# A change to a kernel

A Trainium2 kernel in Tile for eight cores. Each change is traced through the code before it is run; then its result is given, and at the end why.

## The inputs

From the reference program:

~~~python
D_MODEL = 1024
BATCH = 1
SEQ = 1024
DEPTH = 1
N_HEADS = 8
HEAD_DIM = 64
N_KV_HEADS = 2
GROUP = N_HEADS // N_KV_HEADS
ATTN_WIDTH = N_HEADS * HEAD_DIM
KV_WIDTH = 2 * N_KV_HEADS * HEAD_DIM
N_NSA_BRANCHES = 3
CMP_BLOCK = 32
CMP_STRIDE = 16
CMP_HIDDEN = 64
SEL_BLOCK = 64
SEL_TOP_N = 16
WINDOW = 512
Q_BLOCK = 128
POOL_GROUPS = 4
POOL_GROUP_DIM = 128
POOL_WIDTH = POOL_GROUPS * POOL_GROUP_DIM
POOL_WINDOWS = (2, 4, 8, 16)
N_MIXERS = 2
D_FF = 4 * D_MODEL
IN_WIDTH = ATTN_WIDTH + N_NSA_BRANCHES * KV_WIDTH + N_NSA_BRANCHES * N_HEADS + POOL_WIDTH + N_MIXERS * D_MODEL
EPS = 1e-6
NEG = -1e30
FORCE = 1e6
kernel_name = "nsa_pool_gated_hybrid"
_drawn_inputs = setup_float32
def setup_float32(seed: int = 0) -> dict:
    key = jax.random.key(0)
    ks = jax.random.split(key, 16)
    def nrm(k, shape, fan_in):
        return jax.random.normal(k, shape, jnp.float32) * (fan_in ** -0.5)
    def gain(k, shape):
        return 1.0 + 0.02 * jax.random.normal(k, shape, jnp.float32)
    return {
        "x": jax.random.normal(ks[0], (BATCH, SEQ, D_MODEL), jnp.float32),
        "norm1_g": gain(ks[1], (DEPTH, D_MODEL)),
        "w_in": nrm(ks[2], (DEPTH, D_MODEL, IN_WIDTH), D_MODEL),
        "cmp_pe": 0.02 * jax.random.normal(ks[3], (DEPTH, 2, CMP_BLOCK, HEAD_DIM), jnp.float32),
        "cmp_w1": nrm(ks[4], (DEPTH, 2, CMP_BLOCK, HEAD_DIM, CMP_HIDDEN), CMP_BLOCK * HEAD_DIM),
        "cmp_w2": nrm(ks[5], (DEPTH, 2, CMP_HIDDEN, HEAD_DIM), CMP_HIDDEN),
        "w_attn_proj": nrm(ks[6], (DEPTH, ATTN_WIDTH, D_MODEL), ATTN_WIDTH),
        "w_pool": nrm(ks[7], (DEPTH, POOL_GROUPS, POOL_GROUP_DIM, POOL_GROUP_DIM), POOL_GROUP_DIM),
        "pool_scale": gain(ks[8], (DEPTH, POOL_WIDTH)),
        "w_pool_proj": nrm(ks[9], (DEPTH, POOL_WIDTH, D_MODEL), POOL_WIDTH),
        "w_out": nrm(ks[10], (DEPTH, D_MODEL, D_MODEL), D_MODEL),
        "norm2_g": gain(ks[11], (DEPTH, D_MODEL)),
        "w_ff1": nrm(ks[12], (DEPTH, D_MODEL, D_FF), D_MODEL),
        "w_ff2": nrm(ks[13], (DEPTH, D_FF, D_MODEL), D_FF),
        "final_g": gain(ks[14], (D_MODEL,)),
    }
def setup_float32(seed=0):
    import zlib
    import numpy as np
    out = dict(_drawn_inputs(seed))
    spreads = {}
    factors = {'norm1_g': 4.742,
     'cmp_pe': 200.0,
     'pool_scale': 18.338,
     'norm2_g': 13.312,
     'final_g': 23.653}
    for name, (base, spread) in spreads.items():
        noise = np.random.default_rng([zlib.crc32(name.encode()), seed]).standard_normal(out[name].shape)
        drawn = base * np.exp(spread * noise) if base else spread * noise
        out[name] = __import__('jax').numpy.asarray(drawn.astype(out[name].dtype))
    for name, factor in factors.items():
        out[name] = (out[name] * factor).astype(out[name].dtype)
    return out
def setup_inputs():
    return {k: jnp.asarray(v).astype(jnp.bfloat16) for k, v in setup_float32(0).items()}
~~~

## The kernel

This version passes the check below. Parts that the changes do not touch are left out, as marked.

~~~python
from concourse import mybir
import concourse.bass as bass
from concourse.kernels.custom_comms.operand import DstId, remote_transfer
from concourse.libnrt import (
    TRN2_NUM_CORES_PER_NODE as NODE,
    PhysicalAddress,
    get_dma_mask_from_physical,
    logical_to_physical_core_id,
)
BF = mybir.dt.bfloat16
F32 = mybir.dt.float32
ALU = mybir.AluOpType
ACT = mybir.ActivationFunctionType
AX = mybir.AxisListType
ALL = [list(range(8))]
NEGM = -1e30
def input_shard_spec():
    return {"x": (None, ("core_a", "core_b", "hbm"), None)}
def kernel(tc, ins, outs):
# ... lines 20 to 23 left out
    from contextlib import ExitStack
    with ExitStack() as es:
        sb = es.enter_context(tc.sbuf_pool(name="sb", bufs=1))
        wp = es.enter_context(tc.sbuf_pool(name="wp", bufs=5))
        pb = es.enter_context(tc.psum_pool(name="pb", bufs=2))
        pm = es.enter_context(tc.psum_pool(name="pm", bufs=2))
        po = es.enter_context(tc.psum_pool(name="po", bufs=1))
        pf = es.enter_context(tc.psum_pool(name="pf", bufs=1))
        e1s = es.enter_context(ExitStack())
        e1 = e1s.enter_context(tc.sbuf_pool(name="e1", bufs=1))
        def big():
            return pb.tile([128, 1024], F32, name="big")
        def mm1(dt=F32):
            if dt == BF:
                return pm.tile([128, 1024], BF, name="mm1")
            return pm.tile([128, 512], F32, name="mm1")
        def one(pool, name, dt=F32):
            return pool.tile([128, 1024 if dt == BF else 512], dt, name=name)
        chain = []
        gate = []
        def sync_dep(inst, on, why):
            tc.add_manual_dep(inst.ins, on.ins.name,
                              mybir.DependencyInfo(mybir.DependencyClass.Sync, mybir.DependencyReason.DATA),
                              reason=why)
        def load(out, in_, depth=2):
            i = nc.sync.dma_start(out=out, in_=in_)
            if len(chain) >= depth:
                sync_dep(i, chain[-depth], "load pacing")
            if gate:
# ... lines 53 to 60 stand in the diff
        nc.scalar.activation(warm[:], zeros[:, 0:1], ACT.Tanh)
        x_sb = sb.tile([128, 1024], BF, name="x_sb")
        nc.sync.dma_start(out=x_sb[:], in_=x_d)
# ... lines 64 to 70 stand in the diff
        pe_sb = e1.tile([32, 2, 64], BF, name="pe_sb")
        nc.sync.dma_start(out=pe_sb[:], in_=ins["cmp_pe"][0].rearrange("b l d -> l b d"))
        wpi = sb.tile([128, 8, 512], BF, name="wpi")
# ... lines 74 to 148 stand in the diff
        nc.gpsimd.affine_select(out=tri[:], in_=zeros[:, 0:128], pattern=[[-1, 128]], compare_op=ALU.is_ge,
                                fill=NEGM, base=0, channel_multiplier=1)
        edg = sb.tile([128, 128], BF, name="edg")
        nc.gpsimd.affine_select(out=edg[:], in_=zeros[:, 0:128], pattern=[[1, 128]], compare_op=ALU.is_gt,
                                fill=NEGM, base=0, channel_multiplier=-1)
        dsel = sb.tile([128, 8], BF, name="dsel")
        nc.gpsimd.memset(dsel[:], 0.0)
        for b in range(2):
# ... lines 157 to 173 stand in the diff
                                 start=(k == 0), stop=(k == 7))
            return t[:, n * 128:(n + 1) * 128]
        def put(g, out, in_):
# ... lines 177 to 197 stand in the diff
                c = a * 256 + n * 128
# ... lines 199 to 253 stand in the diff
        peT = sb.tile([128, 32], BF, name="peT")
        t = one(pf, "fill", BF)
        nc.tensor.transpose(t[:, 0:32], pe_sb[:].rearrange("l b d -> l (b d)"), ident[0:32, 0:32])
        nc.vector.tensor_copy(peT[:], t[:, 0:32])
        t = one(po, "ops")
        for k in range(2):
            nc.tensor.matmul(t[0:64, k:k + 1], lhsT=cib[0:1, k, :], rhs=ones[0:1, 0:1], start=True, stop=True)
        nc.vector.tensor_copy(caug[:, 0:2], t[0:64, 0:2])
# ... lines 262 to 270 stand in the diff
        def u_proj():
            t = one(pf, "fill")
            for h in range(2):
                for k in range(h * 4, h * 4 + 4):
                    nc.tensor.matmul(t[:], lhsT=hT[:, k, :], rhs=wpi[:, k, :], start=(k == 0), stop=(k == 7))
                yield
            nc.vector.tensor_copy(u[:], t[:])
            with tc.collective(replica_groups=ALL, shared_outs=[uall[96:128]], sems=1) as cc:
                cc.remote_dma_broadcast_einops(uall[96:128], u[96:128], remote_sem=cc.sems[0],
                                               repeat="R p f -> S p R f")
                cc.wait_inc(cc.sems[0], 16, acquire=[uall[96:128]])
        def halo():
            t = one(pf, "fill")
# ... lines 284 to 286 left out
            nc.scalar.copy(uh[96:128, :], t[96:128, :])
# ... lines 288 to 294 left out
        for g, w in enumerate(WIN):
            nc.gpsimd.memset(bms[:, g, :], 1.0 / w)
            nc.gpsimd.memset(bm0[:, g, :], 1.0 / w)
            nc.gpsimd.tensor_copy(bm0[:, g, 0:w], rec[:, 0:w])
            for b_, n in ((bms, 128), (bm0, 16)):
                nc.gpsimd.affine_select(out=b_[:, g, :], in_=b_[:, g, :], pattern=[[1, n]],
                                        compare_op=ALU.is_ge, fill=0.0, base=0, channel_multiplier=-1)
                nc.gpsimd.affine_select(out=b_[:, g, :], in_=b_[:, g, :], pattern=[[-1, n]],
                                        compare_op=ALU.is_ge, fill=0.0, base=w - 1, channel_multiplier=1)
                nc.gpsimd.tensor_tensor(b_[:, g, :], b_[:, g, :], ident[:, 0:n], op=ALU.subtract)
# ... lines 305 to 315 stand in the diff
                                    self_[96:128, 0:8].unsqueeze(2).to_broadcast([32, 8, 32]), op=ALU.mult)
        wpl = sb.tile([128, 4, 128], BF, name="wpl")
        wpp = sb.tile([128, 4, 1024], BF, name="wpp")
        wap = sb.tile([128, 4, 1024], BF, name="wap")
        wmg = []
        for m in (1, 0):
            w = wp.tile([128, 8, 1024], BF, name="wbig")
# ... lines 323 to 325 left out
            wmg.append(w)
# ... lines 327 to 344 left out
        load(fg[:], ins["final_g"][:].unsqueeze(0).to_broadcast([128, 1024]))
        wf2 = [wp.tile([128, 8, 1024], BF, name="wbig") for _ in range(4)]
        for h in range(2):
            for m in range(4):
                for q in range(2):
                    load(wf2[m][:, q * 4:q * 4 + 4, h * 512:(h + 1) * 512],
                         f2v[:, m * 8 + q * 4:m * 8 + q * 4 + 4, h * 512:(h + 1) * 512])
        e1s.close()
        e2s = es.enter_context(ExitStack())
        e2 = e2s.enter_context(tc.sbuf_pool(name="e2", bufs=1, reuse_waits="tile"))
        Cf = C[:].rearrange("p r t -> p (r t)")
# ... lines 356 to 369 stand in the diff
                    p = slice(b * 64, b * 64 + 64)
                    nc.tensor.matmul(t[p, 0:63], lhsT=w1[p, l, :], rhs=Cf[p, l:l + 993:16], start=(l == 0),
# ... lines 372 to 395 stand in the diff
        def cmp_attn():
            S = big()
            for i in range(8):
                sl = S[:, i * 64:(i + 1) * 64]
                nc.tensor.matmul(sl, lhsT=QK[0:68, i, 0, :], rhs=KC[0:68, :], start=True, stop=False)
                nc.tensor.matmul(sl, lhsT=cmask[:, i * 128:(i + 1) * 128], rhs=ident[0:64, 0:64], start=False,
                                 stop=True)
            Sv = S[:, 0:512].rearrange("p (a b) -> p a b", a=8)
            mc = e2.tile([128, 8], F32, name="mc")
            nc.vector.tensor_reduce(mc[:], Sv, axis=AX.X, op=ALU.max)
            nc.vector.tensor_scalar(mc[:], mc[:], -1e20, None, op0=ALU.max)
            sc = e2.tile([128, 8, 64], F32, name="sc")
            nc.vector.tensor_tensor(sc[:], Sv, mc[:].unsqueeze(2).to_broadcast([128, 8, 64]), op=ALU.subtract)
            Pc = e2.tile([128, 512], BF, name="Pc")
            nc.scalar.activation(Pc[:], sc[:].rearrange("p a b -> p (a b)"), ACT.Exp)
            yield
            yield
            yield
            t = mm1(BF)
            for a in range(4):
                nc.tensor.transpose(t[:, a * 128:(a + 1) * 128], Pc[:, a * 128:(a + 1) * 128], ident[:])
            PcT = e2.tile([128, 4, 128], BF, name="PcT")
            nc.vector.tensor_copy(PcT[:].rearrange("p a b -> p (a b)"), t[:, 0:512])
            yield
            ob = [big()[:, 0:512].rearrange("p (a b) -> p a b", a=4) for _ in range(2)]
            for i in range(8):
                z = i % 2
                nc.tensor.matmul(ob[z][:, i // 2, 0:65], lhsT=PcT[z * 64:z * 64 + 64, i // 2, :],
                                 rhs=VC[z * 64:z * 64 + 64, :], start=True, stop=True)
            rc = e2.tile([128, 8], F32, name="rc")
            for z in range(2):
                nc.vector.tensor_scalar(rc[:, z::2], ob[z][:, :, 64], 1e-30, None, op0=ALU.max)
            nc.vector.reciprocal(rc[:], rc[:])
            nc.vector.tensor_tensor(rc[:], rc[:], N[:, :, 130], op=ALU.mult)
            for z in range(2):
                nc.vector.tensor_tensor(ocw[:, z::2, :], ob[z][:, :, 0:64],
                                        rc[:, z::2].unsqueeze(2).to_broadcast([128, 4, 64]), op=ALU.mult)
        def max_pass(hf):
            for jj in range(2):
                i = hf * 2 + jj
                for br in range(2):
                    k0 = 0 if br == 0 else max(0, i - 4)
                    S = big()
                    n = i + 1 - k0
                    for c0 in range(0, n, 4):
                        cn = min(4, n - c0)
                        last = c0 + cn == n
                        edge = br == 1 and c0 == 0 and i >= 4
                        nc.tensor.matmul(S[:, c0 * 128:(c0 + cn) * 128], lhsT=QK[0:KR, i, 0, :],
                                         rhs=QK[0:KR, k0 + c0:k0 + c0 + cn, 1 + br, :], start=True,
                                         stop=not (last or edge))
                        if last:
                            nc.tensor.matmul(S[:, (n - 1) * 128:n * 128], lhsT=ident[:], rhs=tri[:], start=False,
                                             stop=not edge)
                        if edge:
                            nc.tensor.matmul(S[:, 0:128], lhsT=ident[:], rhs=edg[:], start=False, stop=True)
                    nc.vector.tensor_reduce(mx[hf][:, br, i:i + 1], S[:, 0:n * 128], axis=AX.X, op=ALU.max)
                    yield
            nm = sb.tile([128, 16], BF, name=f"nm{hf}")
            nc.vector.tensor_scalar(nm[:], mx[hf][:].rearrange("p a b -> p (a b)"), -1e20, -1.0, op0=ALU.max,
                                    op1=ALU.mult)
            t = mm1(BF)
            nc.tensor.transpose(t[96:112, 0:128], nm[:], ident[:], tile_position=(0, 96))
            nc.vector.tensor_tensor(
                QK[96:112, hf * 2:hf * 2 + 2, 0, :],
                t[96:112, 0:128].unsqueeze(1).to_broadcast([16, 2, 128]),
                dsel[96:112, hf * 2:hf * 2 + 2].unsqueeze(2).to_broadcast([16, 2, 128]), op=ALU.mult)
            yield
        wsum = []
        last_pv = [None]
        def exp_pass(hf):
            q_lo = hf * 2
            got = []
            for br in range(2):
                segs = []
                for kt in range(0, q_lo + 2):
                    a = max(kt, q_lo)
                    b = q_lo + 1 if br == 0 else min(q_lo + 1, kt + 4)
                    if a <= b:
                        segs.append((kt, a, b + 1))
                banks = []
                for s in sorted(segs, key=lambda s: s[1] - s[2]):
                    for bk in banks:
                        if sum(z[2] - z[1] for z in bk) + s[2] - s[1] <= 4:
                            bk.append(s)
                            break
                    else:
                        banks.append([s])
                P = e2.tile([128, len(banks) * 512], BF, name=f"P{hf}{br}")
                where = {}
                for b0, bk in enumerate(banks):
                    S = mm1()
                    off = 0
                    for kt, a, b in bk:
                        n = (b - a) * 128
                        diag = a == kt
                        edge = br == 1 and b - 1 == kt + 4
                        nc.tensor.matmul(S[:, off:off + n], lhsT=QK[0:KR, kt, 1 + br, :],
                                         rhs=QK[0:KR, a:b, 0, :], start=True, stop=not (diag or edge))
                        if diag:
                            nc.tensor.matmul(S[:, off:off + 128], lhsT=tri[:], rhs=ident[:], start=False,
                                             stop=not edge)
                        if edge:
                            nc.tensor.matmul(S[:, off + n - 128:off + n], lhsT=edg[:], rhs=ident[:], start=False,
# ... lines 500 to 505 left out
                    yield
                got.append(where)
            ops = one(po, "ops")
            ov = ops[:, 0:260].rearrange("p (a b c) -> p a b c", a=2, b=2)
            for z in range(2):
                i = q_lo + z
                for br in range(2):
                    kts = sorted(kt for (kt, ii_) in got[br] if ii_ == i)
                    for n_, kt in enumerate(kts):
# ... lines 515 to 521 stand in the diff
            wt = e2.tile([128, 2, 2, 64], F32, name=f"wt{hf}")
            nc.vector.tensor_tensor(wt[:], ov[:, :, :, 0:64], rl[:].unsqueeze(3).to_broadcast([128, 2, 2, 64]),
                                    op=ALU.mult)
            nc.vector.tensor_tensor(wt[:, :, 0, :], wt[:, :, 0, :], wt[:, :, 1, :], op=ALU.add)
            wsum.append((q_lo, wt))
            last_pv[0] = pv
        def flush(eng=nc.vector):
            while wsum:
                q_lo, wt = wsum.pop(0)
                eng.tensor_tensor(o_all[:, q_lo:q_lo + 2, :], wt[:, :, 0, :], ocw[:, q_lo:q_lo + 2, :],
                                        op=ALU.add)
        th = sb.tile([128, 2, 8, 128], BF, name="th")
        def merge_gate(m, c4):
            t = one(pf, "fill")
            for c in range(4):
                for k in range(8):
                    nc.tensor.matmul(t[:, c * 128:(c + 1) * 128],
                                     lhsT=wmg[1 - m][:, k, (c4 * 4 + c) * 128:(c4 * 4 + c + 1) * 128],
                                     rhs=hT[:, k, :], start=(k == 0), stop=(k == 7))
                yield
            nc.scalar.activation(th[:, m, c4 * 4:c4 * 4 + 4, :].rearrange("p a b -> p (a b)"), t[:], ACT.Tanh,
                                 scale=0.5)
        bb = sb.tile([128, 8, 128], BF, name="bb")
        def pool_branch():
            halo()
            yield
            t = one(pf, "fill")
# ... lines 549 to 553 left out
            yield
            pT = sb.tile([128, 4, 128], BF, name="pT")
            nc.vector.tensor_copy(pT[:].rearrange("p a b -> p (a b)"), t[:])
            t = one(pf, "fill")
            for g in range(4):
                nc.tensor.matmul(t[:, g * 128:(g + 1) * 128], lhsT=wpl[:, g, :], rhs=pT[:, g, :], start=True, stop=True)
            yield
            yp = sb.tile([128, 4, 128], BF, name="yp")
            nc.vector.tensor_tensor(yp[:], t[:].rearrange("p (a b) -> p a b", a=4),
                                    gT[:, 16:20].unsqueeze(2).to_broadcast([128, 4, 128]), op=ALU.mult)
            for q in range(2):
                t = one(pf, "fill")
# ... lines 566 to 569 left out
                yield
                nc.vector.scalar_tensor_tensor(bb[:, q * 4:q * 4 + 4, :], th[:, 1, q * 4:q * 4 + 4, :], 1.0,
                                               t[:].rearrange("p (a b) -> p a b", a=4), op0=ALU.add, op1=ALU.mult)
        def run(*streams):
            streams = [iter(x) for x in streams]
            while streams:
                for x in list(streams):
                    if next(x, run) is run:
                        streams.remove(x)
        def some(x, n):
            for _ in range(n):
                if next(x, run) is run:
                    return
                yield
        def fillers():
            yield from u_proj()
            yield from merge_gate(1, 0)
            yield from merge_gate(1, 1)
            yield from pool_branch()
# ... lines 589 to 607 stand in the diff
            cc.wait_inc(cc.sems[0], 16, acquire=[om[:]])
# ... lines 609 to 615 stand in the diff
        omf = om[:].rearrange("p a b -> p (a b)")
        for g in range(4):
            nc.tensor.transpose(tv[:, g, :], omf[:, g * 128:(g + 1) * 128], ident[:])
        nc.vector.tensor_copy(oT[:], tv)
        yT = lt.tile([128, 8, 128], BF, name="yT")
        for q in range(2):
            t = mm1()
            tv = t[:].rearrange("p (a b) -> p a b", a=4)
            for c in range(4):
                for g in range(4):
                    nc.tensor.matmul(tv[:, c, :], lhsT=wap[:, g, (q * 4 + c) * 128:(q * 4 + c + 1) * 128],
                                     rhs=oT[:, g, :], start=(g == 0), stop=(g == 3))
            ya = lt.tile([128, 4, 128], BF, name=f"ya{q}")
            nc.vector.scalar_tensor_tensor(ya[:], th[:, 0, q * 4:q * 4 + 4, :], 1.0, tv, op0=ALU.add, op1=ALU.mult)
            nc.vector.tensor_tensor(yT[:, q * 4:q * 4 + 4, :], ya[:], bb[:, q * 4:q * 4 + 4, :], op=ALU.add)
        pc = ((0, 512), (512, 768), (768, 1024))
        xp = [one(po, "ops"), one(pf, "fill"), big()]
        for p, (c0, c1) in zip(xp, pc):
            nc.tensor.matmul(p[:, 0:c1 - c0], lhsT=two[:], rhs=x_sb[:, c0:c1], start=True, stop=False)
        for kh in range(2):
            for p, (c0, c1) in zip(xp, pc):
                for k in range(kh * 4, kh * 4 + 4):
                    nc.tensor.matmul(p[:, 0:c1 - c0], lhsT=yT[:, k, :], rhs=wo[:, k, c0:c1], start=False, stop=(k == 7))
        x2 = lt.tile([128, 1024], F32, name="x2")
        x2b = lt.tile([128, 1024], BF, name="x2b")
        for n, (p, (c0, c1)) in enumerate(zip(xp, pc)):
            if n == 1:
                nc.scalar.activation(x2b[:, c0:c1], p[:, 0:c1 - c0], ACT.Copy, scale=0.5)
            else:
                nc.vector.tensor_scalar(x2b[:, c0:c1], p[:, 0:c1 - c0], 0.5, None, op0=ALU.mult)
        h2T = lt.tile([128, 8, 128], BF, name="h2T")
        ta = mm1(BF)[:, 0:512].rearrange("p (a b) -> p a b", a=4)
        tb = [mm1(BF)[:, 0:256].rearrange("p (a b) -> p a b", a=2),
              pb.tile([128, 2048], BF, name="big")[:, 0:256].rearrange("p (a b) -> p a b", a=2)]
        for k in range(8):
            nc.tensor.transpose(ta[:, k, :] if k < 4 else tb[k // 2 - 2][:, k % 2, :], x2b[:, k * 128:(k + 1) * 128],
                                ident[:])
        nc.vector.tensor_tensor(h2T[:, 0:4, :], ta, gT[:, 8:12].unsqueeze(2).to_broadcast([128, 4, 128]), op=ALU.mult)
        for k in (4, 5):
            nc.scalar.activation(h2T[:, k, :], tb[0][:, k - 4, :], ACT.Copy, scale=gT[:, 8 + k:9 + k])
        nc.vector.tensor_tensor(h2T[:, 6:8, :], tb[1], gT[:, 14:16].unsqueeze(2).to_broadcast([128, 2, 128]),
                                op=ALU.mult)
        for p, (c0, c1) in zip(xp, pc):
            nc.scalar.activation(x2[:, c0:c1], p[:, 0:c1 - c0], ACT.Copy, scale=0.5)
        def sumsq(src, n, out, eng):
            sq = lt.tile([128, 512], BF, name="sqj")
            if eng is nc.scalar:
                nc.scalar.activation(sq[:, 0:n], src, ACT.Square, scale=1.0 / 32, accum_out=out)
            else:
                nc.vector.scalar_tensor_tensor(sq[:, 0:n], src, 1.0 / 1024, src, op0=ALU.mult, op1=ALU.mult,
                                               accum_out=out)
# ... lines 667 to 692 left out
        for n, (c0, c1) in enumerate(PC):
# ... lines 694 to 712 left out
        with tc.collective(replica_groups=ALL, shared_outs=[ev[:], evs[:]], sems=3) as cc:
            for arm in tc.SwitchCoreId([mybir.EngineType.Pool], n=NODE if nodes[0] == nodes[1] else 4 * NODE):
# ... lines 715 to 718 left out
                if r:
                    pa = PhysicalAddress.from_phys(phys[lg - r])
                    def to0(h, src, dst):
                        return remote_transfer(dst_ids=[DstId(rid=pa.rid, pnc=pa.pnc)], dma_engine_mask=masks[r],
                                               remote_sem=cc.sems[h].sem, src=src, dst=dst)
# ... lines 724 to 726 left out
                else:
                    n = sum(bin(m).count("1") for m in masks[1:])
                    cc.wait_entry_barrier(synchronizes=[ev[:], evs[:]])
                    for h, (c0, c1) in enumerate(PC):
                        cc.wait_inc(cc.sems[h], n * (2 if h == 2 else 1),
                                    acquire=[ev[:, 1:8, c0:c1]] + ([evs[:, 1:8]] if h == 2 else []))
        for h, (c0, c1) in enumerate(PC):
# ... lines 734 to 745 left out
~~~

## The check

Each version is built for the chip and then run in the instruction-level simulator with its race detector on. The run must end, and the outputs must be finite and agree with the reference within bounds. A version can fail by a data race, a semaphore race, a deadlock, NaN or inf, wrong values, a read of memory that it has not written, or a refusal by the build. The simulator fills memory that was never written with NaN and refuses most reads of bytes that still belong to an earlier tile. Tile gives a tile its slot at its first write; tiles of one tag take their slots in the order in which the code first writes them, while other ready work may be reordered; a deadlock over slots is found when the kernel is built. The race detector takes semaphore waits and drains, with what follows from them, as order. Queue order serves between TensorE's matmuls and transposes, except in the row-tile case below; on another engine it does not order a compute instruction's write after an earlier compute instruction's read, whatever the distance. It also counts as data races, when nothing orders them, two engines on one PSUM bank and 32-partition quadrant, reads included; two matmuls from different row tiles of one tiling mode into one bank and quadrant; and two Pool instructions in which different Q7 cores both read or both write the same 16 partitions, the cores being counted from each operand's start partition. A wait on an engine's compute instruction covers its earlier compute instructions. Most reads of SBUF or PSUM bytes last written under another tensor's name are refused, padding included.

## Change 1, to the kernel above

~~~diff
--- before.py
+++ after.py
@@ -53,8 +53,9 @@
                 sync_dep(i, gate.pop(), "exchange first")
             chain.append(i)
             return i
-        pool_order = ExitStack()
-        pool_order.enter_context(tc.manual_schedule(engines={mybir.EngineType.Pool, mybir.EngineType.PE}))
+        order = ExitStack()
+        order.enter_context(tc.manual_schedule(engines={
+            mybir.EngineType.Pool, mybir.EngineType.PE, mybir.EngineType.DVE, mybir.EngineType.Activation}))
         zeros = sb.tile([128, 512], BF, name="zeros")
         nc.vector.memset(zeros[:], 0.0)
         warm = sb.tile([128, 1], F32, name="warm")
@@ -64,7 +65,7 @@
         gv = e1.tile([20, 128], BF, name="gv")
         nc.sync.dma_start(out=gv[0:8, :], in_=ins["norm1_g"][0].rearrange("(a b) -> a b", b=128))
         wa = e1.tile([128, 8, 1304], BF, name="wa")
-        for c0, c1 in ((512, 768), (768, 1152), (0, 256), (256, 512), (1152, 1304)):
+        for c0, c1 in ((768, 1152), (0, 256), (256, 512), (512, 768), (1152, 1304)):
             load(wa[:, :, c0:c1], w_in_d[:, :, c0:c1], depth=9)
         nc.sync.dma_start(out=gv[8:16, :], in_=ins["norm2_g"][0].rearrange("(a b) -> a b", b=128))
         nc.sync.dma_start(out=gv[16:20, :], in_=ins["pool_scale"][0].rearrange("(a b) -> a b", b=128))
@@ -74,75 +75,88 @@
         w1 = sb.tile([128, 32, 64], BF, name="w1")
         w2 = sb.tile([128, 64], BF, name="w2")
         w1v = ins["cmp_w1"][0].rearrange("b l d h -> b d l h")
-        wt_ps = mm1()
-        for _ in range(14):
-            nc.tensor.matmul(wt_ps[:], lhsT=zeros[:, 0:128], rhs=zeros[:], start=True, stop=True)
+        def keep_warm(n):
+            t = big()
+            for _ in range(n):
+                nc.tensor.matmul(t[:, 0:512], lhsT=zeros[:, 0:128], rhs=zeros[:], start=True, stop=True)
+        keep_warm(4)
         ident = sb.tile([128, 128], BF, name="ident")
         ones = sb.tile([128, 128], BF, name="ones")
         mhalf = sb.tile([128, 1], F32, name="mhalf")
-        nc.gpsimd.memset(mhalf[:], -0.5)
-        nc.gpsimd.memset(ones[:], 1.0)
-        nc.gpsimd.affine_select(out=ident[:], in_=ones[:], pattern=[[-1, 128]], compare_op=ALU.is_equal,
-                                fill=0.0, base=0, channel_multiplier=1)
-        gT = sb.tile([128, 20], F32, name="gT")
-        t = mm1(BF)
-        nc.tensor.transpose(t[:, 0:8], gv[0:8, :], ident[0:8, 0:8])
-        nc.vector.tensor_copy(gT[:, 0:8], t[:, 0:8])
-        def rms_rstd(src, name, pool):
-            sq = pool.tile([128, 1024], BF, name="sq_junk")
-            ss = pool.tile([128, 2], F32, name=f"ss_{name}")
-            nc.scalar.activation(sq[:, 0:512], src[:, 0:512], ACT.Square, scale=1.0 / 32, accum_out=ss[:, 0:1])
-            nc.vector.scalar_tensor_tensor(sq[:, 512:1024], src[:, 512:1024], 1.0 / 1024, src[:, 512:1024],
-                                           op0=ALU.mult, op1=ALU.mult, accum_out=ss[:, 1:2])
-            r = pool.tile([128, 1], F32, name=f"rs_{name}")
-            nc.vector.tensor_scalar(r[:], ss[:, 0:1], ss[:, 1:2], 1e-6, op0=ALU.add, op1=ALU.add)
-            nc.gpsimd.tensor_tensor(r[:], r[:], mhalf[:], op=ALU.pow)
-            return r
-        def norm_T(src, gcol, name, pool, hpool):
-            r = rms_rstd(src, name, pool)
-            xs = pool.tile([128, 1024], BF, name=f"xs_{name}")
-            nc.vector.tensor_scalar(xs[:], src, r[:], None, op0=ALU.mult)
-            hT = hpool.tile([128, 8, 128], BF, name=f"hT_{name}")
-            ta = mm1(BF)[:, 0:640].rearrange("p (a b) -> p a b", a=5)
-            tb = mm1(BF)[:, 0:384].rearrange("p (a b) -> p a b", a=3)
-            for k in range(8):
-                nc.tensor.transpose(ta[:, k, :] if k < 5 else tb[:, k - 5, :], xs[:, k * 128:(k + 1) * 128], ident[:])
-            nc.vector.tensor_tensor(hT[:, 0:5, :], ta, gT[:, gcol:gcol + 5].unsqueeze(2).to_broadcast([128, 5, 128]),
-                                    op=ALU.mult)
-            for k in range(5, 8):
-                nc.scalar.activation(hT[:, k, :], tb[:, k - 5, :], ACT.Copy, scale=gT[:, gcol + k:gcol + k + 1])
-            return hT
-        Nsend = e1.tile([128, 8, 144], BF, name="Nsend")
-        QK = sb.tile([128, 8, 3, 128], BF, name="QK")
-        KC = sb.tile([128, 64], BF, name="KC")
         ii = e1.tile([128, 8, 2], F32, name="ii")
         aug = e1.tile([128, 3, 8, 64], BF, name="aug")
         ci = e1.tile([1, 2, 64], F32, name="ci")
+        cib = e1.tile([1, 2, 64], BF, name="cib")
         caug = e1.tile([64, 64], BF, name="caug")
-        zc = e1.tile([64, 1024], BF, name="zc")
+        QKt = sb.tile([128, 8, 400], BF, name="QKt")
+        QK = QKt[:, :, 0:384].rearrange("p r (a b) -> p r a b", a=3)
+        KC = sb.tile([128, 64], BF, name="KC")
+        Tsend = e1.tile([64, 8, 400], BF, name="Tsend")
+        Ts = Tsend[:, :, 0:384].rearrange("p r (a b) -> p r a b", a=3)
+        Csend = e1.tile([128, 8, 128], BF, name="Csend")
+        Nsend = e1.tile([128, 8, 134], BF, name="Nsend")
+        C = sb.tile([128, 8, 128], BF, name="C")
+        N = sb.tile([128, 8, 134], BF, name="N")
         nc.vector.memset(aug[:], 0.0)
-        nc.vector.memset(QK[64:128, :, 0, :], 0.0)
-        nc.vector.memset(zc[:], 0.0)
+        nc.gpsimd.memset(ones[:], 1.0)
         nc.gpsimd.iota(ii[:, :, 0], pattern=[[128, 8]], base=0, channel_multiplier=0,
                        allow_small_or_imprecise_dtypes=True)
         nc.gpsimd.iota(ii[:, :, 1], pattern=[[0, 8]], base=0, channel_multiplier=1,
                        allow_small_or_imprecise_dtypes=True)
+        nc.gpsimd.affine_select(out=ident[:], in_=ones[:], pattern=[[-1, 128]], compare_op=ALU.is_equal,
+                                fill=0.0, base=0, channel_multiplier=1)
+        nc.vector.tensor_scalar(aug[:, 0, :, 2:4], ii[:], -1.0, None, op0=ALU.mult)
+        nc.vector.tensor_copy(aug[:, 1, :, 0:2], ii[:])
+        nc.vector.tensor_copy(aug[:, 2, :, 0:2], ii[:])
+        nc.vector.memset(aug[:, 0, :, 0:2], 1.0)
+        for k in (1, 2):
+            nc.vector.memset(aug[:, k, :, 2:4], 1.0)
+            nc.vector.memset(aug[:, k, :, 32 + 8 * (k - 1):40 + 8 * (k - 1)], 1.0)
+        nc.gpsimd.memset(mhalf[:], -0.5)
+        nc.gpsimd.memset(Tsend[:, :, 384:400], 0.0)
+        for s in range(8):
+            nc.gpsimd.memset(Tsend[:, s, 384:385], 2.0 ** -(s + 1))
+            c = 384 + s if s else 393
+            nc.gpsimd.memset(Tsend[:, s, c:c + 1], 1.0)
+        augT = []
+        for k in range(3):
+            t = one(po, "ops", BF) if k == 2 else mm1(BF)
+            tv = t[:].rearrange("p (a b) -> p a b", a=8)
+            for j in range(8):
+                nc.tensor.transpose(tv[64:128, j, :], aug[:, k, j, :], ident[:])
+            augT.append(tv)
+        gT = sb.tile([128, 20], F32, name="gT")
+        sq = e1.tile([128, 1024], BF, name="sq_junk")
+        ss = e1.tile([128, 2], F32, name="ss_n1")
+        nc.scalar.activation(sq[:, 0:512], x_sb[:, 0:512], ACT.Square, scale=1.0 / 32, accum_out=ss[:, 0:1])
+        nc.vector.scalar_tensor_tensor(sq[:, 512:1024], x_sb[:, 512:1024], 1.0 / 1024, x_sb[:, 512:1024],
+                                       op0=ALU.mult, op1=ALU.mult, accum_out=ss[:, 1:2])
+        rs1 = e1.tile([128, 1], F32, name="rs_n1")
+        nc.vector.tensor_scalar(rs1[:], ss[:, 0:1], ss[:, 1:2], 1e-6, op0=ALU.add, op1=ALU.add)
+        nc.gpsimd.tensor_tensor(rs1[:], rs1[:], mhalf[:], op=ALU.pow)
+        nc.scalar.copy(QK[64:128, :, 2, :], augT[2][64:128])
+        nc.vector.tensor_copy(QK[64:128, :, 0, :], augT[0][64:128])
+        xs = e1.tile([128, 1024], BF, name="xs_n1")
+        nc.vector.tensor_scalar(xs[:], x_sb[:], rs1[:], None, op0=ALU.mult)
+        hT = sb.tile([128, 8, 128], BF, name="hT_n1")
+        tg = mm1(BF)
+        nc.tensor.transpose(tg[:, 0:8], gv[0:8, :], ident[0:8, 0:8])
+        keep_warm(1)
+        ta = pb.tile([128, 2048], BF, name="big")[:, 0:640].rearrange("p (a b) -> p a b", a=5)
+        tb = one(pf, "fill", BF)[:, 0:384].rearrange("p (a b) -> p a b", a=3)
+        for k in range(8):
+            nc.tensor.transpose(ta[:, k, :] if k < 5 else tb[:, k - 5, :], xs[:, k * 128:(k + 1) * 128], ident[:])
+        nc.vector.tensor_copy(gT[:, 0:8], tg[:, 0:8])
+        nc.vector.tensor_tensor(hT[:, 0:5, :], ta, gT[:, 0:5].unsqueeze(2).to_broadcast([128, 5, 128]), op=ALU.mult)
+        for k in range(5, 8):
+            nc.scalar.activation(hT[:, k, :], tb[:, k - 5, :], ACT.Copy, scale=gT[:, k:k + 1])
+        nc.vector.tensor_copy(QK[64:128, :, 1, :], augT[1][64:128])
         nc.gpsimd.memset(Nsend[:], 1.0)
-        for s in range(8):
-            nc.gpsimd.memset(Nsend[:, s, 133:134], 2.0 ** -(s + 1))
-        nc.gpsimd.memset(Nsend[:, :, 134:144], 0.0)
-        for s in range(8):
-            c = 133 + s if s else 142
-            nc.gpsimd.memset(Nsend[:, s, c:c + 1], 1.0)
-        nc.gpsimd.memset(aug[:, 0, :, 0:2], 1.0)
-        for k in (1, 2):
-            nc.gpsimd.memset(aug[:, k, :, 2:4], 1.0)
-            nc.gpsimd.memset(aug[:, k, :, 32 + 8 * (k - 1):40 + 8 * (k - 1)], 1.0)
-        hT = norm_T(x_sb[:], 0, "n1", e1, sb)
         nc.gpsimd.iota(ci[:, 0, :], pattern=[[128, 8], [0, 8]], base=0, channel_multiplier=0,
                        allow_small_or_imprecise_dtypes=True)
         nc.gpsimd.iota(ci[:, 1, :], pattern=[[0, 8], [16, 8]], base=31, channel_multiplier=0,
                        allow_small_or_imprecise_dtypes=True)
+        nc.gpsimd.tensor_copy(cib[:], ci[:])
         nc.gpsimd.memset(caug[:], 0.0)
         nc.gpsimd.memset(caug[:, 2:4], 1.0)
         tri = sb.tile([128, 128], BF, name="tri")
@@ -157,17 +171,14 @@
             nc.gpsimd.affine_select(out=dsel[96:112, :], in_=dsel[96:112, :], pattern=[[-1, 8]],
                                     compare_op=ALU.not_equal, fill=1.0, base=-8 * b, channel_multiplier=1)
         cmask = sb.tile([64, 1024], BF, name="cmask")
-        nc.gpsimd.affine_select(out=cmask[:], in_=zc[:], pattern=[[1, 1024]], compare_op=ALU.is_ge,
-                                fill=NEGM, base=-31, channel_multiplier=-16)
+        for b in range(2):
+            nc.gpsimd.affine_select(out=cmask[:, b * 512:(b + 1) * 512], in_=zeros[0:64, :], pattern=[[1, 512]],
+                                    compare_op=ALU.is_ge, fill=NEGM, base=512 * b - 31, channel_multiplier=-16)
         VC = sb.tile([128, 65], BF, name="VC")
         nc.gpsimd.memset(VC[:, 64:65], 1.0)
         mx = [sb.tile([128, 2, 8], F32, name=f"mx{i}") for i in range(4)]
         for i in range(4):
             nc.gpsimd.memset(mx[i][:], 0.0)
-        two = sb.tile([128, 128], BF, name="two")
-        nc.gpsimd.tensor_scalar(two[:], ident[:], 2.0, None, op0=ALU.mult)
-        Tsend = e1.tile([64, 8, 3, 128], BF, name="Tsend")
-        Csend = e1.tile([128, 8, 128], BF, name="Csend")
         def proj_T(t, n, cols):
             for k in range(8):
                 nc.tensor.matmul(t[:, n * 128:(n + 1) * 128], lhsT=cols(k), rhs=hT[:, k, :],
@@ -177,21 +188,26 @@
             return (nc.scalar.copy if g else nc.vector.tensor_copy)(out, in_)
         def cols(c):
             return lambda k: wa[:, k, c:c + 128]
-        Cc = e1.tile([128, 2, 128], BF, name="Cc")
-        for half in range(2):
-            t = proj_T(one(po, "ops") if half else one(pf, "fill"), 0, cols(512 + 128 * half))
+        gth = e1.tile([128, 24], F32, name="gth")
+        def proj_V(br):
+            t = one(po, "ops") if br else one(pf, "fill")
+            c, n = ((896, 128), (1152, 152))[br]
+            for k in range(8):
+                nc.tensor.matmul(t[:, 0:n], lhsT=hT[:, k, :], rhs=wa[:, k, c:c + n], start=(k == 0), stop=(k == 7))
+            if br:
+                nc.scalar.activation(gth[:], t[:, 128:152], ACT.Tanh, scale=0.5)
             for g in range(2):
-                put(half, Cc[half * 64:half * 64 + 64, g, :], t[g * 64:g * 64 + 64])
-        for g in range(2):
-            nc.vector.tensor_copy(Csend[:, 4 * g:4 * g + 4, :], Cc[:, g, :].unsqueeze(1).to_broadcast([128, 4, 128]))
+                put(br and not g, Nsend[:, 4 * g:4 * g + 4, br * 65:br * 65 + 64],
+                    t[:, g * 64:(g + 1) * 64].unsqueeze(1).to_broadcast([128, 4, 64]))
         Kc = e1.tile([64, 2, 2, 128], BF, name="Kc")
         for br in range(2):
             t = proj_T(mm1(), 0, cols(768 + 256 * br))
             for g in range(2):
                 put(br, Kc[:, g, br, :], t[g * 64:g * 64 + 64])
         for g in range(2):
-            lastK = nc.vector.tensor_copy(Tsend[:, 4 * g:4 * g + 4, 1:3, :],
+            nc.vector.tensor_copy(Ts[:, 4 * g:4 * g + 4, 1:3, :],
                                   Kc[:, g, :, :].unsqueeze(1).to_broadcast([64, 4, 2, 128]))
+        proj_V(0)
         for a in range(2):
             t = big()
             for n in range(2):
@@ -199,55 +215,36 @@
                 proj_T(t, n, cols(c))
             tv = t[:, 0:256].rearrange("p (a b) -> p a b", a=2)
             for z in range(2):
-                dst = Tsend[:, 4 * a + z:4 * a + 4:2, 0, :]
-                if a:
-                    nc.scalar.activation(dst, tv[z * 64:z * 64 + 64], ACT.Copy, scale=0.125)
+                dst = Ts[:, 4 * a + z:4 * a + 4:2, 0, :]
+                if z:
+                    lastT = nc.scalar.activation(dst, tv[z * 64:z * 64 + 64], ACT.Copy, scale=0.125)
                 else:
                     nc.vector.tensor_scalar(dst, tv[z * 64:z * 64 + 64], 0.125, None, op0=ALU.mult)
-        gth = e1.tile([128, 24], F32, name="gth")
-        for br in range(2):
-            t = one(po, "ops") if br else one(pf, "fill")
-            c, n = ((896, 128), (1152, 152))[br]
-            for k in range(8):
-                nc.tensor.matmul(t[:, 0:n], lhsT=hT[:, k, :], rhs=wa[:, k, c:c + n], start=(k == 0), stop=(k == 7))
-            if br:
-                nc.scalar.activation(gth[:], t[:, 128:152], ACT.Tanh, scale=0.5)
+        Cc = e1.tile([128, 2, 128], BF, name="Cc")
+        for half in range(2):
+            t = proj_T(mm1(), 0, cols(512 + 128 * half))
             for g in range(2):
-                lastN = put(br, Nsend[:, 4 * g:4 * g + 4, br * 65:br * 65 + 64],
-                            t[:, g * 64:(g + 1) * 64].unsqueeze(1).to_broadcast([128, 4, 64]))
+                put(half, Cc[half * 64:half * 64 + 64, g, :], t[g * 64:g * 64 + 64])
+        for g in range(2):
+            lastC = nc.vector.tensor_copy(Csend[:, 4 * g:4 * g + 4, :], Cc[:, g, :].unsqueeze(1).to_broadcast([128, 4, 128]))
+        proj_V(1)
         lastN = nc.vector.tensor_scalar(Nsend[:, :, 130:133], gth[:].rearrange("p (h b) -> p h b", b=3), 0.5, 0.5,
                                         op0=ALU.mult, op1=ALU.add)
-        C = sb.tile([128, 8, 128], BF, name="C")
-        N = sb.tile([128, 8, 144], BF, name="N")
-        with tc.collective(replica_groups=ALL, shared_outs=[QK[0:64], C[:], N[:]], sems=3) as cc:
+        with tc.collective(replica_groups=ALL, shared_outs=[QKt[0:64], C[:], N[:]], sems=3) as cc:
             pat = "R p S f -> S p R f"
+            cc.remote_dma_broadcast_einops(QKt[0:64], Tsend[:], remote_sem=cc.sems[2], rearrange=pat)
             cc.remote_dma_broadcast_einops(C[:], Csend[:], remote_sem=cc.sems[0], rearrange=pat)
-            cc.remote_dma_broadcast_einops(QK[0:64].rearrange("p r a b -> p r (a b)"),
-                                           Tsend[:].rearrange("p r a b -> p r (a b)"),
-                                           remote_sem=cc.sems[2], rearrange=pat)
             cc.remote_dma_broadcast_einops(N[:], Nsend[:], remote_sem=cc.sems[1], rearrange=pat)
+            cc.wait_inc(cc.sems[2], 16, acquire=[QKt[0:64]])
             cc.wait_inc(cc.sems[0], 16, acquire=[C[:]])
-            cc.wait_inc(cc.sems[2], 16, acquire=[QK[0:64]])
             cc.wait_inc(cc.sems[1], 16, acquire=[N[:]])
-        gate.append(lastK)
+        gate.append(lastC)
         load(w1[0:64, :, :], w1v[0], depth=9)
         gate.append(lastN)
         load(w1[64:128, :, :], w1v[1], depth=9)
         load(w2[:], ins["cmp_w2"][0].rearrange("b h e -> (b h) e"), depth=9)
         for q in range(2):
             load(wpi[:, q * 4:q * 4 + 4, :], w_in_d[:, q * 4:q * 4 + 4, 1304:1816], depth=3)
-        statq = sb.tile([128, 8, 128], BF, name="statq")
-        nc.vector.tensor_scalar(aug[:, 0, :, 2:4], ii[:], -1.0, None, op0=ALU.mult)
-        for k in (1, 2):
-            nc.vector.tensor_copy(aug[:, k, :, 0:2], ii[:])
-        for k in range(3):
-            t = mm1(BF)
-            tv = t[:].rearrange("p (a b) -> p a b", a=8)
-            for j in range(8):
-                nc.tensor.transpose(tv[64:128, j, :], aug[:, k, j, :], ident[:])
-            put(k == 2, statq[64:128, :, :] if k == 0 else QK[64:128, :, k, :], tv[64:128])
-        cib = e1.tile([1, 2, 64], BF, name="cib")
-        nc.vector.tensor_copy(cib[:], ci[:])
         t = one(pf, "fill", BF)
         nc.tensor.transpose(t[:, 0:20], gv[:], ident[0:20, 0:20])
         nc.vector.tensor_copy(gT[:, 8:20], t[:, 8:20])
@@ -262,9 +259,7 @@
         t = one(po, "ops", BF)
         nc.tensor.transpose(t[64:128, 0:64], caug[:], ident[0:64, 0:64])
         nc.vector.tensor_copy(KC[64:128, :], t[64:128, 0:64])
-        wt_ps = big()
-        for _ in range(8):
-            nc.tensor.matmul(wt_ps[:, 0:512], lhsT=zeros[:, 0:128], rhs=zeros[:], start=True, stop=True)
+        keep_warm(2)
         u = sb.tile([128, 512], BF, name="u")
         uall = sb.tile([128, 8, 512], BF, name="uall")
         uh = sb.tile([128, 512], BF, name="uh")
@@ -305,11 +300,14 @@
             nc.gpsimd.memset(bhs[96:128, g, :], 1.0 / w)
             nc.gpsimd.affine_select(out=bhs[96:128, g, :], in_=bhs[96:128, g, :], pattern=[[-1, 128]],
                                     compare_op=ALU.is_ge, fill=0.0, base=w - 1 - 32, channel_multiplier=1)
+        two = sb.tile([128, 128], BF, name="two")
+        nc.gpsimd.tensor_scalar(two[:], ident[:], 2.0, None, op0=ALU.mult)
         nc.gpsimd.tensor_tensor(bm0[:], bm0[:], bms[:, :, 0:16], op=ALU.subtract)
         self_ = sb.tile([128, 9], F32, name="self_")
         sel = sb.tile([128, 8, 32], BF, name="sel")
         def select():
-            nc.vector.tensor_copy(self_[:], N[:, 0, 134:143])
+            for b in range(2):
+                nc.vector.tensor_copy(self_[b * 64:b * 64 + 64, :], QKt[0:64, 0, 385:394])
             nc.vector.scalar_tensor_tensor(bms[:, :, 0:16], bm0[:], self_[:, 8:9], bms[:, :, 0:16], op0=ALU.mult,
                                            op1=ALU.add)
             nc.vector.tensor_tensor(sel[96:128], ident[96:128, 96:128].unsqueeze(1).to_broadcast([32, 8, 32]),
@@ -356,14 +354,13 @@
         hg = e2.tile([128, 64], BF, name="hg")
         nc.vector.memset(hg[:, 63:64], 0.0)
         peb = sb.tile([128, 1], F32, name="peb")
-        def pe_bias():
+        def compress():
             t = one(po, "ops")
             for b in range(2):
                 p = slice(b * 64, b * 64 + 64)
                 for l in range(32):
                     nc.tensor.matmul(t[p, 64:65], lhsT=w1[p, l, :], rhs=peT[p, l:l + 1], start=(l == 0), stop=(l == 31))
             nc.vector.tensor_copy(peb[:], t[:, 64:65])
-        def compress_mm():
             t = one(po, "ops")
             for l in range(32):
                 for b in range(2):
@@ -372,24 +369,26 @@
                                      stop=(l == 31))
             hx = e2.tile([128, 64], F32, name="hx")
             nc.scalar.activation(hx[:, 0:63], t[:, 0:63], ACT.Identity, bias=peb[:])
+            yield
             h2_ = e2.tile([128, 64], F32, name="h2_")
             nc.vector.tensor_tensor(h2_[:, 0:63], hx[:, 0:63], hx[:, 0:63], op=ALU.mult)
             nc.vector.tensor_scalar(h2_[:, 0:63], h2_[:, 0:63], 0.044715, 1.0, op0=ALU.mult, op1=ALU.add)
             nc.vector.tensor_tensor(h2_[:, 0:63], h2_[:, 0:63], hx[:, 0:63], op=ALU.mult)
             nc.scalar.activation(h2_[:, 0:63], h2_[:, 0:63], ACT.Tanh, scale=0.7978845608028654)
+            yield
             nc.vector.scalar_tensor_tensor(hg[:, 0:63], h2_[:, 0:63], 1.0, hx[:, 0:63], op0=ALU.add, op1=ALU.mult)
-        def compress_out():
+            yield
             t = one(po, "ops")
             nc.tensor.matmul(t[0:64, 0:64], lhsT=w2[0:64, :], rhs=hg[0:64, :], start=True, stop=True)
-            nc.vector.tensor_scalar(KC[0:64, :], t[0:64, 0:64], 0.5, None, op0=ALU.mult)
-            t = one(po, "ops")
             for z in range(2):
-                nc.tensor.matmul(t[z * 64:z * 64 + 64, 0:64], lhsT=hg[64:128, :], rhs=w2[64:128, :], start=True,
+                nc.tensor.matmul(t[z * 64:z * 64 + 64, 64:128], lhsT=hg[64:128, :], rhs=w2[64:128, :], start=True,
                                  stop=True)
-            nc.vector.tensor_scalar(VC[:, 0:64], t[:, 0:64], 0.5, None, op0=ALU.mult)
+            nc.scalar.activation(KC[0:64, :], t[0:64, 0:64], ACT.Copy, scale=0.5)
+            nc.scalar.activation(VC[:, 0:64], t[:, 64:128], ACT.Copy, scale=0.5)
+            yield
         slope = sb.tile([128, 1], F32, name="slope")
-        nc.vector.tensor_copy(slope[64:68, :], N[64:68, 0, 133:134])
-        nc.vector.tensor_scalar(QK[64:68, :, 0, :], statq[64:68], slope[64:68, :], None, op0=ALU.mult)
+        nc.vector.tensor_copy(slope[64:68, :], QKt[0:4, 0, 384:385])
+        nc.vector.tensor_scalar(QK[64:68, :, 0, :], QK[64:68, :, 0, :], slope[64:68, :], None, op0=ALU.mult)
         KR = 128
         o_all = sb.tile([128, 8, 64], BF, name="o_all")
         ocw = e2.tile([128, 8, 64], F32, name="ocw")
@@ -515,7 +514,6 @@
                         pv = nc.tensor.matmul(ov[:, z, br, :], lhsT=got[br][(kt, i)],
                                               rhs=N[:, kt, br * 65:br * 65 + 65], start=(n_ == 0),
                                               stop=(n_ == len(kts) - 1))
-                    yield
             rl = e2.tile([128, 2, 2], F32, name=f"rl{hf}")
             nc.vector.reciprocal(rl[:], ov[:, :, :, 64])
             nc.vector.tensor_tensor(rl[:], rl[:], N[:, q_lo:q_lo + 2, 131:133], op=ALU.mult)
@@ -589,19 +587,17 @@
             yield from merge_gate(0, 0)
             yield from merge_gate(0, 1)
         fill = fillers()
-        m0 = max_pass(0)
-        run(some(m0, 4))
-        pe_bias()
-        compress_mm()
-        run(m0)
-        run(max_pass(1), exp_pass(0), some(fill, 3))
-        compress_out()
+        m = [max_pass(q) for q in range(4)]
+        run(some(m[0], 4))
+        run(some(m[1], 2))
+        run(m[0])
+        run(m[1], exp_pass(0))
         select()
-        run(max_pass(2), exp_pass(1), some(fill, 2))
-        run(max_pass(3), exp_pass(2), cmp_attn(), some(fill, 6))
+        run(m[2], exp_pass(1), compress())
+        run(m[3], exp_pass(2), cmp_attn(), some(fill, 3))
         flush()
-        run(exp_pass(3), some(fill, 6))
-        flush(nc.vector)
+        run(exp_pass(3))
+        flush()
         om = sb.tile([128, 8, 64], BF, name="om")
         with tc.collective(replica_groups=ALL, shared_outs=[om[:]], sems=1) as cc:
             cc.remote_dma_broadcast_einops(om[:], o_all[:], remote_sem=cc.sems[0], rearrange="R p S f -> S p R f")
@@ -609,7 +605,7 @@
         e2s.close()
         lt = es.enter_context(tc.sbuf_pool(name="lt", bufs=1, reuse_waits="tile"))
         run(fill)
-        pool_order.close()
+        order.close()
         oT = lt.tile([128, 4, 128], BF, name="oT")
         t = mm1(BF)
         tv = t[:, 0:512].rearrange("p (a b) -> p a b", a=4)
~~~

### Trace

1. The diff in order.
 - `order` replaces `pool_order` and adds DVE and Activation to the manual schedule.
 - The `wa` loads change order.
 - `keep_warm(n)` writes zeros products into `big` tiles.
 - The norm is inlined: `rs1`, `xs`, `hT`, with tags `mm1`, `big` and `fill`.
 - `aug` and its transposes move up, into `mm1`, `mm1` and `ops`.
 - `QKt` [128,8,400] contains `QK`; `Tsend` is [64,8,400]; `Nsend` and `N` shrink to 134 columns. Slope and selector flags move from `N` to `QKt` columns 384:394.
 - `cmask` is built in halves from `zeros`; `two` moves down; `zc` and `statq` go.
 - `proj_V` is split out, `Cc` comes later, and the gates become `lastC` and `lastN`. The collective's order becomes sems 2, 0, 1.
 - `compress` becomes one generator, and its KC and VC products share one `ops` tile.
 - A `yield` leaves `exp_pass`; the streams at the end are rearranged.

2. Can a fixed order on four engines deadlock over slots at the start? `mm1` has two slots: `augT[0]` takes slot 0, `augT[1]` slot 1, and `tg` needs slot 0 again. `nc.vector.tensor_copy(QK[64:128, :, 0, :], augT[0][64:128])` is written before `tg`. The `Kc` tiles br=0 and br=1 need the slots freed by the `gT[:, 0:8]` copy and by the copy of `augT[1]`, both earlier. In `big`, `keep_warm(4)`, `keep_warm(1)` and `ta` alternate, and the first is finished before `ta`. `ops` with `augT[2]` is freed by `nc.scalar.copy` before `proj_V(1)`. `fill` with `tb` is freed by the three activations before `proj_V(0)`. Each wait points backwards in program order.

3. Do the new `aug` rows give the old values? `aug` is zeroed, columns 0:2 of plane 0 are 1 and 2:4 are -`ii`; planes 1 and 2 get `ii`, ones, and ones at 32:40 or 40:48. Transposed, they fill all of `QK[64:128]` in its three planes, with zeros at rows 96:112 of plane 0. The slope is applied later by `QK[64:68, :, 0, :]` times `slope[64:68, :]` in place. The operand and the scalar both start at partition 64, and the factor is a power of two. This equals the old `statq` product.

4. Do the flags arrive at the right place? The pattern "R p S f -> S p R f" gives core S the value `Tsend[:, S, :]` of core 0 in `QKt[0:64, 0]`. Column 384 is `2.0 ** -(s + 1)`. For s=1 the one is at 385, for s=4 at 388, for s=7 at 391, and for s=0 at 393. `QKt[0:64, 0, 385:394]` gives nine columns with indices 0, 3, 6 and 8, as the old 134:143 did from core 0 upward. Both halves of `self_` are written, and `slope[64:68]` comes from rows 0:4. Partition-shifting copies also appear in `put(half, Cc[...], t[...])`. Rows 64:128 of columns 384:400 are unwritten, and no printed line reads them.

5. Is `Nsend` complete? It is memset to 1.0, then 0:64, 65:129 and 130:133 are written; 64, 129 and 133 stay 1. Readers of `N` take 0:65, 65:130, column 130 and 131:133. `Tsend` columns 0:384 are written by the `Ts` copies: planes 1:3 for both g, and plane 0 for heads 4a+z and 4a+z+2. All before the broadcasts.

6. Do two engines meet in a bank in the projections? The query tile is read by DVE on partitions 0:64 and by ACT on 64:128, which are different quadrants. In `proj_V(1)` `put(br and not g, ...)` is ACT for g=0 and DVE for g=1 on one bank and all quadrants. These are two engines within one tile, a pair for which Tile inserts the wait. Closed.

7. `cmask`: base `512 * b - 31` over 512 columns gives -31 and 481, the same predicate as 1024 columns at -31. `zeros[0:64, :]` is written by DVE at the start. The five `wa` ranges still cover 0:1304. `gate.append(lastC)` names an instruction that depends only on loads already issued.

8. Do streams hold a single-slot tile across a yield? In `exp_pass`, after `ops = one(po, "ops")` no yield remains, so `compress` cannot take `ops` inside. `compress` finishes reading each `ops` tile before its next yield: `hx` reads the second before the first `yield`. `fill` is used only inside the filler stream once the runs begin. `cmp_attn` needs KC and VC, and `compress()` ends in the run before it. The two `ob` tiles need both `big` slots, while `max_pass` reduces its `S` before yielding.

9. The merged output of `compress`:
 `nc.tensor.matmul(t[0:64, 0:64], lhsT=w2[0:64, :], rhs=hg[0:64, :], ...)`
 `nc.tensor.matmul(t[z * 64:z * 64 + 64, 64:128], lhsT=hg[64:128, :], rhs=w2[64:128, :], ...)`.
 The first has K=64 from partition 0 and M=64 onto partitions 0:64: a 64x64 tile at row 0, column 0. For z=0 the second has K=64 from partition 64 and M=64 onto partitions 0:64: a 64x64 tile at row 64, column 0. For z=1 the output is on 64:128, other quadrants. `t` is one 2 KiB bank, so the first product and z=0 write the same bank in quadrants 0 and 1 from different row tiles of one tiling mode.

10. Does disjointness of columns 0:64 and 64:128 help? No: the Trainium skill's PSUM page says that different row tiles cannot access one bank at the same time, that software must keep them apart, and that two TensorE writes from different row tiles of one tiling mode into one bank and quadrant raise the collision. The bits are not the trouble, since each product is a single matmul and clearing bits leaves data.

11. Does a wait stand between the two? Both need the same `hg`, `w2` and the free `ops` slot, so the second has no new producer to wait for. The old code had `nc.vector.tensor_scalar(KC[0:64, :], t[0:64, 0:64], ...)` and then a new `ops` tile in the single slot: the VC matmuls had to wait for a DVE read that itself waited for the KC matmul. That release is gone, and KC and VC are now read after all three matmuls. Tile leaves two TensorE instructions to queue order, which is not enough across row tiles of one tiling mode. Fixed PE order places z=0 directly behind the KC product.

12. Do other pairs share this? In the `w1` loops row tile 0 goes to partitions 0:64 and row tile 64 to 64:128, different quadrants. In `cmp_attn`, z=0 and z=1 go to separate `ob[z]` tiles. Only the merged tile joins row tiles of one tiling mode in one bank and quadrant.

13. Weighing: slots, flags, shapes and values close in steps 2 to 8. The unordered pair in steps 9 to 11 is present on every schedule, and the detector counts it whatever the columns. The forecast is a data race in PSUM, between the KC matmul and the z=0 VC matmul in `compress`.

Verdict before the run: it fails with a data race (chance of passing: 5 in 100).

### Result

The version failed with a data race.

~~~text
concourse.bass_interp.WorkerRaceCondition: Worker process crashed during simulation: 1 (exit code 1), 2 (exit code 1), 3 (exit code 1), 4 (exit code 1), 5 (exit code 1), 6 (exit code 1), 7 (exit code 1), 8 (exit code 1)
Worker 1 raised bass_rust.PsumBankConflict: PSUM bank conflict (core 0): PE WRITE(ops_839) and the earlier PE WRITE(ops_839) both use PSUM bank 6, partitions 0-31, and nothing orders them: the earlier instruction is PE instruction #624 and engine PE is only synchronized with PE instructions through #602. PSUM collision: two Tensor Engine matmuls from different row tiles (stationary operands at SBUF partitions 0 and 64, tiling mode 64x64) write the same PSUM bank quadrant (partitions 0-63 and 0-63) without ordering. The PE array runs different row tiles of one tiling mode concurrently; on trn2  [cut]
Prior Instruction I-840 :  PE Matmult wait:S[DVE_88]>=66 out=[dt.float32@ops_839_set:[[512, 64], [1, 64]]] in=[dt.bfloat16@hg_573_set:[[64, 64], [1, 64]], dt.bfloat16@w2_137_set:[[64, 64], [1, 64]]] start_tensor_calc=True stop_tensor_calc=True tile_size=(64, 64) tile_position=(0, 0) ldweights=False  layer=timed_kernel
Current Instruction I-841 :  PE Matmult out=[dt.float32@ops_839_set+64:[[512, 64], [1, 64]]] in=[dt.bfloat16@w2_137_set+4096:[[64, 64], [1, 64]], dt.bfloat16@hg_573_set+4096:[[64, 64], [1, 64]]] start_tensor_calc=True stop_tensor_calc=True tile_size=(64, 64) tile_position=(64, 0) ldweights=False  layer=timed_kernel
Prior Instruction Traceback:
File "kernel.py", line 596, in kernel
run(m[2], exp_pass(1), compress())
File "kernel.py", line 575, in run
if next(x, run) is run:
File "kernel.py", line 382, in compress
nc.tensor.matmul(t[0:64, 0:64], lhsT=w2[0:64, :], rhs=hg[0:64, :], start=True, stop=True)
Current Instruction Tra
~~~

## Trying a fix

Steps 9 to 11 found it: I-840 at tile_position (0, 0) is the KC product, I-841 at (64, 0) the z=0 VC product. Both write ops_839 in bank 6, partitions 0-63; I-841 carries no wait, and PE is synchronized only through #602.

~~~diff
--- before.py
+++ after.py
@@ -381,8 +381,9 @@
             t = one(po, "ops")
             nc.tensor.matmul(t[0:64, 0:64], lhsT=w2[0:64, :], rhs=hg[0:64, :], start=True, stop=True)
+            nc.scalar.activation(KC[0:64, :], t[0:64, 0:64], ACT.Copy, scale=0.5)
+            t = one(po, "ops")
             for z in range(2):
                 nc.tensor.matmul(t[z * 64:z * 64 + 64, 64:128], lhsT=hg[64:128, :], rhs=w2[64:128, :], start=True,
                                  stop=True)
-            nc.scalar.activation(KC[0:64, :], t[0:64, 0:64], ACT.Copy, scale=0.5)
             nc.scalar.activation(VC[:, 0:64], t[:, 64:128], ACT.Copy, scale=0.5)
             yield
~~~

The single `ops` slot makes the VC products wait for the KC activation, which waits for the KC product, so the row tiles are ordered. No bank is added, and the wait points backwards in the fixed order, with no yield between. z=0 and z=1 share row tile 64 and use different quadrants. The remaining risk is a fault after this point, in the rearranged streams, which the stopped simulation never reached. Chance of passing: 79 in 100.

The patched version passed the check.

The pass confirms that ordering the VC products after the KC product is enough in the simulator; the patched version was not run on a chip. The patch cures the fault: the `ops` slot makes them wait for the KC read. It gives up the tile that KC and VC shared and any overlap of that read with the VC products. A `mm1` tile for either result would be another place to mend.

## Why change 1 failed

TensorE queue order does not separate row tiles of one tiling mode, and disjoint columns of a bank do not help: the Trainium skill's PSUM page and the message agree. Before the change, the release of the one-slot `ops` protected these lines.

A chip would be expected to report it too: that page gives error 1004 for such pairs at 4 or more fp32 columns, and each product here has 64. Not run on a chip.

The trace in hindsight. Steps 9 to 11 decided it and hold. Step 8's sentence on `fill` holds only until `run(fill)` ends, since `xp` takes a `fill` tile after it. Step 12's "Only the merged tile joins row tiles" rests partly on left-out lines, since lines of `halo`, of `pool_branch` and of the code after `sumsq` are not printed. The pass of the patched version supports, for the checker, that no other pair of row tiles of one tiling mode meets unordered in a bank and quadrant, because only the lines of the merged tile were changed. That pass also supports the slot, flag and coverage findings of steps 2 to 8 in the simulator, apart from the sentence on `fill`. The trace named no second fault, and none showed.

To carry over. When two small matmul results are merged into one PSUM tile, compare the stationary operands' start partitions and the output quadrants. If the row tiles of one tiling mode differ and the outputs share a bank and a quadrant, look for a wait that the merge removed, because queue order and separate columns do not protect the pair.
